# A change to a kernel

A Trainium2 kernel in Tile. Each change is traced through the code before it is run; then its result is given, and at the end why.

## The inputs

From the reference program:

~~~python
D_MODEL = 1024
BATCH = 1
SEQ = 256
DEPTH = 2
CONV_CH = D_MODEL // 2
CONV_WIDTH = 31
DIFF_QK_DIM = 64
DIFF_V_DIM = 2 * DIFF_QK_DIM
DIFF_HEADS = D_MODEL // 256
MOBA_HEAD_DIM = 64
MOBA_HEADS = D_MODEL // 128
MOBA_BLOCK = 256
MOBA_TOPK = 3
MOBA_Q_CHUNK = 32
ATTN_Q_BLOCK = 128
D_FF = 4 * D_MODEL
ROPE_THETA = 10000.0
N_BRANCHES = 3
LN_EPS = 1e-5
NEG = -1e30
DEEPNORM_ALPHA = (2.0 * DEPTH) ** 0.25
DEEPNORM_BETA = (8.0 * DEPTH) ** -0.25
COLS_CONV = 2 * CONV_CH
COLS_DIFF_QK = 2 * DIFF_HEADS * DIFF_QK_DIM
COLS_DIFF_V = DIFF_HEADS * DIFF_V_DIM
COLS_MOBA = MOBA_HEADS * MOBA_HEAD_DIM
COLS_GATE = N_BRANCHES * D_MODEL
IN_COLS = COLS_CONV + 2 * COLS_DIFF_QK + COLS_DIFF_V + 3 * COLS_MOBA + COLS_GATE
DEPTH_2 = 1
N_HEADS = 8
HEAD_DIM = 64
ATTN_WIDTH = N_HEADS * HEAD_DIM
KV_RANK = 128
IDX_HEADS = 8
IDX_DIM = 64
TOPK_MAX = 256
Q_BLOCK = 128
CHUNK = 128
GMLP_GROUPS = 4
GMLP_GROUP_DIM = 128
GMLP_WIDTH = GMLP_GROUPS * GMLP_GROUP_DIM
NUM_BUCKETS = 32
def setup_inputs(seed=0):
    out = dict(first_inputs(seed))
    for name, value in second_inputs(seed + 1).items():
        if name != "x":
            out[name + "_2"] = value
    return out
def setup_inputs(seed=0):
    import zlib
    import numpy as np
    out = dict(_drawn_inputs(seed))
    spreads = {}
    factors = {'b_gate': 5.037,
     'conv_b': 4.14,
     'conv_ln_g': 10.295,
     'conv_ln_b': 4.185,
     'lam_q1': 5.681,
     'lam_k1': 2.8,
     'lam_q2': 3.899,
     'lam_k2': 5.542,
     'diff_subln_g': 4.717,
     'b_ff1': 3.237,
     'kv_norm_g_2': 64.0,
     'ln_v_g_2': 162.52,
     'ln_v_b_2': 63.808,
     'b_spatial_2': 143.972,
     'norm1_g_2': 3.248,
     'norm2_g_2': 16.386,
     'router_group_b_2': 20.917,
     'router_expert_b_2': 50.815,
     'final_norm_g_2': 200.0,
     'rel_bias_2': 5.256}
    for name, (base, spread) in spreads.items():
        noise = np.random.default_rng([zlib.crc32(name.encode()), seed]).standard_normal(out[name].shape)
        drawn = base * np.exp(spread * noise) if base else spread * noise
        out[name] = __import__('jax').numpy.asarray(drawn.astype(out[name].dtype))
    for name, factor in factors.items():
        out[name] = (out[name] * factor).astype(out[name].dtype)
    return out
~~~

## The kernel

This version passes the check below. Parts that the changes do not touch are left out, as marked.

~~~python
import math
from contextlib import ExitStack
import numpy as np
import concourse.bass as bass
import concourse.tile as tile
from concourse import mybir
from concourse._compat import with_exitstack
F32 = mybir.dt.float32
F32R = mybir.dt.float32r
BF16 = mybir.dt.bfloat16
I32 = mybir.dt.int32
AF = mybir.ActivationFunctionType
OP = mybir.AluOpType
AX = mybir.AxisListType.X
PSUM = bass.MemoryType.PSUM
T = 256
D = 1024
DEPTH = 2
NEG = -1e30
ALPHA = (2.0 * DEPTH) ** 0.25
CAP = 64
NE = 32
def _tm(w):
    k, n = w.shape
    kk = 2048 // n
    return [w[i * kk * 128:(i + 1) * kk * 128].reshape(kk, 128, n).transpose(1, 0, 2).reshape(128, 2048)
            for i in range(k // (128 * kk))]
def _fm(w):
    k, n = w.shape
    nk = k // 128
    nt = 2048 // (nk * 128)
    out = []
    for i in range(n // (128 * nt)):
        b = w[:, i * nt * 128:(i + 1) * nt * 128].reshape(nk, 128, nt, 128)
        out.append(b.transpose(1, 2, 0, 3).reshape(128, 2048))
    return out
def _rope_perm():
    cols = []
    for bank in range(2):
        for half in range(2):
            for m in range(4):
                base = (bank * 4 + m) * 64 + half * 32
                cols.extend(range(base, base + 32))
    return np.array(cols)
_O1 = dict(ca=0, cg=512, dq=1024, dk=1536, dv=2048, mq=2560, mk=3072, mv=3584, g=4096)
_O2 = dict(q=0, ckv=512, qi=640, ki=1152, wi=1216, u=1224, v=1736, ga=2248, gb=3272)
def _stream(p):
    rp = _rope_perm()
    units = []
    def put(pieces):
        for i in range(0, len(pieces), 2):
            units.append(np.concatenate(pieces[i:i + 2], axis=1))
    for l in range(DEPTH):
        w = p["w_in"][l]
# ... lines 55 to 68 left out
        for i in range(9):
            if i < 8:
                put((_fm if i else _tm)(f1[:, i * 512:(i + 1) * 512]))
            if i:
                put(_tm(f2[(i - 1) * 512:i * 512]))
# ... lines 74 to 87 left out
    for u in units:
        _UNITS.append((off, u.shape[1] // 1024))
        off += u.size
    return np.concatenate([u.reshape(-1) for u in units])
_UNITS = []
def _experts(p):
    g, u, d = (p[k][0] for k in ("w_gate_2", "w_up_2", "w_down_2"))
    gu = np.concatenate([g.reshape(NE, 8, 128, 256), u.reshape(NE, 8, 128, 256)], axis=3)
    gu = gu.transpose(0, 2, 1, 3).reshape(NE, 128, 4096)
    dn = d.reshape(NE // 2, 2, 2, 128, 1024).transpose(0, 3, 1, 2, 4).reshape(NE // 2, 128, 4096)
    return gu, dn
_COLS = {}
def _colpack(p, second):
    parts, off = [], 0
    def put(name, a):
        nonlocal off
        full = np.zeros((128, a.shape[1]), np.float32)
        full[:a.shape[0]] = a
        parts.append(full)
        _COLS[name] = off
        off += a.shape[1]
    fm = lambda v: v.reshape(-1, 128).T
    for l in range(0 if second else DEPTH):
        put(f"bg{l}", fm(p["b_gate"][l]))
        put(f"cw{l}", p["conv_w"][l][:, 0].reshape(31, 4, 128).transpose(2, 1, 0).reshape(128, 124))
# ... lines 113 to 116 left out
        put(f"bf1{l}", fm(p["b_ff1"][l]))
    if not second:
        put("rel", p["rel_bias_2"])
        return np.concatenate(parts, axis=1)
    put("wuk", p["w_uk_2"][0].reshape(128, 512))
    put("wuv", p["w_uv_2"][0].reshape(128, 512))
    put("wsp", p["w_spatial_2"][0].transpose(2, 0, 1).reshape(128, 512))
    rw = np.concatenate([p["router_group_w_2"][0], p["router_expert_w_2"][0]], axis=1)
    put("rw", rw.reshape(8, 128, 36).transpose(1, 0, 2).reshape(128, 288))
# ... lines 126 to 128 left out
_SECOND = ("kvg", "rb", "rw", "wuk", "wuv", "wsp")
_ROWS = {}
def _rowpack(p):
    parts, off = [], 0
    def put(name, a):
        nonlocal off
        parts.append(a.reshape(-1))
        _ROWS[name] = (off, a.size)
        off += a.size
# ... lines 138 to 151 left out
def _t5_bucket(n):
    nf = np.maximum(n, 1).astype(np.float32)
    large = 16 + (np.log(nf / np.float32(16)) / np.float32(np.log(8.0)) * np.float32(16)).astype(np.int32)
    return np.where(n < 16, n, np.minimum(large, 31))
_CONS = {}
def _constpack():
    parts, off = [], 0
    def put(name, a):
        nonlocal off
        full = np.zeros((128, a.shape[1]), np.float32)
        full[:a.shape[0]] = a
        parts.append(full)
        _CONS[name] = off
        off += a.shape[1]
    put("id", np.eye(128, dtype=np.float32))
    i = np.arange(128)
    put("mneg", np.where(i[None, :] > i[:, None], np.float32(NEG), np.float32(0)))
    put("tri", (i[:, None] < i[None, :]).astype(np.float32))
    put("tril", (i[:, None] <= i[None, :]).astype(np.float32))
    pos = np.arange(T, dtype=np.float32)
    inv = (np.float32(10000.0) ** (-np.arange(0, 64, 2, dtype=np.float32) / np.float32(64))).astype(np.float32)
    ang = (pos[:, None] * inv[None, :]).astype(np.float32)
    cos, sin = np.cos(ang).T, np.sin(ang).T
    put("cos", np.tile(cos, (4, 1)).astype(np.float32))
    put("sin", np.tile(sin, (4, 1)).astype(np.float32))
    put("iota", np.tile(np.arange(64, dtype=np.float32)[None], (128, 1)))
    put("desc", np.tile((64 - np.arange(32, dtype=np.float32))[None], (128, 1)))
    m = np.arange(384)
    buck = _t5_bucket(np.maximum(255 - m, 0))
    put("buck", (np.arange(32)[:, None] == buck[None, :]).astype(np.float32))
    return np.concatenate(parts, axis=1)
def _pack(inputs):
    p = {k: np.asarray(v) for k, v in inputs.items()}
    x = p["x"][0]
    gu, dn = _experts(p)
    return {
        "ws": _stream(p),
        "wgu": gu,
        "wdn": dn,
        "cols": _colpack(p, False),
        "cols2": _colpack(p, True),
        "rows": _rowpack(p),
        "cons": _constpack(),
        "xt": x.reshape(2, 128, D).transpose(1, 0, 2).reshape(128, 2048),
        "xf": x.T.reshape(8, 128, T).transpose(1, 0, 2).reshape(128, 2048),
    }
@with_exitstack
def net_kernel(ctx: ExitStack, tc: tile.TileContext, ws, wgu, wdn, cols, cols2, rows, cons, xt, xf, out, dbg=None):
    nc = tc.nc
    V, S, G, PE, SP = nc.vector, nc.scalar, nc.gpsimd, nc.tensor, nc.sync
    dbg = dbg or (lambda name, ap: None)
    cp = ctx.enter_context(tc.tile_pool(name="cp", bufs=1))
    wrp = ctx.enter_context(tc.tile_pool(name="wrp", bufs=3))
    sp = ctx.enter_context(tc.tile_pool(name="sp", bufs=2))
    early = ExitStack()
    wsp = early.enter_context(tc.tile_pool(name="wsp", bufs=5))
    bp = early.enter_context(tc.tile_pool(name="bp", bufs=1))
    pools = {"u": early.enter_context(tc.tile_pool(name="up", bufs=17))}
    pp = ctx.enter_context(tc.tile_pool(name="pp", bufs=2, space=PSUM))
    def U(name, dt=F32):
        return pools["u"].tile([128, 1024], dt, tag="u", name=name)
    def B(name, tag, dt=F32):
        return pp.tile([128, 512], dt, tag="tm" if tag == "tm" else "w", name=name, bufs=4)
    def sm(name, n, dt=F32, bufs=None):
        size, nb = next(c for c in ((96, 16), (384, 8), (512, 6)) if n <= c[0])
        t = sp.tile([128, size], dt, tag=f"s{size}", name=name, bufs=nb)
        return t[:, :n]
    CW, NW = cons.shape[1], cols.shape[1]
    ct = cp.tile([128, CW], F32, name="ct")
    pt = bp.tile([128, NW], F32, name="pt")
    X0 = [U("x0"), U("x0")]
    wt = cp.tile([128, 1], F32, name="wt")
    G.memset(wt, 0.0)
    S.activation(wt, wt, AF.Tanh)
    def con(name, n):
        return ct[:, _CONS[name]:_CONS[name] + n]
    par2 = []
    def col(name, i=0, n=1):
        o = _COLS[name] + i
        if name in _SECOND:
            t = par2[o // 1024]
            return t[:, o % 1024:o % 1024 + n]
        return pt[:, o:o + n]
    ident = con("id", 128)
    identb = cp.tile([128, 128], BF16, name="identb")
    mneg3 = bp.tile([128, 384], BF16, name="mneg3")
    expo = cp.tile([128, 16], F32, name="expo")
    epsd = cp.tile([128, 2], F32, name="epsd")
    def row(name, tile_ap=None):
        o, n = _ROWS[name]
        t = U("row") if tile_ap is None else tile_ap
        SP.dma_start(t[:, :n], bass.AP(tensor=rows.tensor, offset=rows.offset + o, ap=[[0, 128], [1, n]]))
        return t[:, :n]
    def rstd(var, eps, n, scale=None):
        a = sm("rs_a", 16)
        if scale is None:
            V.tensor_scalar(a[:, :n], var, eps, None, op0=OP.add)
        else:
            V.tensor_scalar(a[:, :n], var, scale, eps, op0=OP.mult, op1=OP.add)
        r = sm("rs_r", 16, bufs=4)
        G.tensor_tensor(r[:, :n], a[:, :n], expo[:, :n], op=OP.pow)
        return r[:, :n]
    def rstd_rows(ss, eps):
        r = sm("rs_r", 16)
        G.tensor_tensor(r[:, 1:2], ss, epsd[:, 0:1] if eps == 1e-5 else epsd[:, 1:2], op=OP.add)
        G.tensor_tensor(r[:, 0:1], r[:, 1:2], expo[:, 0:1], op=OP.pow)
        return r[:, 0:1]
    def row32(name):
        r = row(name)
        S.activation(r, r, AF.Copy, scale=32.0)
        return r
    sources = [(bass.AP(tensor=ws.tensor, offset=ws.offset + o, ap=[[n * 1024, 128], [1, n * 1024]]), n)
               for o, n in _UNITS]
    ND = len(sources)
    for p in range(NE // 2):
        sources += [(wgu[2 * p], 4), (wgu[2 * p + 1], 4), (wdn[p], 4)]
    qmap = [(u, r) for u in range(ND) for r in range(sources[u][1])]
    raws, quarts, last_low = {}, {}, []
    LA = 2
    NX = 5
    def load(u):
        if u < len(sources) and u not in raws:
            n = sources[u][1]
            pool = pools["x"] if u >= ND and (u - ND) % (3 + NX) > 2 else wrp
            t = pool.tile([128, 4096], F32, tag="raw", name="raw")
            if u > 1:
                SP.dma_start(t[:, :n * 1024], sources[u][0])
            else:
                for r in range(n):
                    if u == 0 and r % 2 == 0:
                        SP.dma_start(X0[r // 2], xf[:, r * 512:(r + 2) * 512])
                    SP.dma_start(t[:, r * 1024:(r + 1) * 1024], sources[u][0][:, r * 1024:(r + 1) * 1024])
            if u == 1:
                SP.dma_start(ct, cons)
                SP.dma_start(pt, cols)
            raws[u] = t
    def ahead(u):
        for i in range(u + 1):
            if i < ND + 3 or "x" in pools:
                load(i)
    def split(q):
        if q in quarts or q >= len(qmap):
            return
        u, r = qmap[q]
        ahead(u)
        raw = raws[u][:, r * 1024:(r + 1) * 1024]
        wh = wsp.tile([128, 1024], F32R, tag="wh", name="wh")
        wl = wsp.tile([128, 1024], F32R, tag="wl", name="wl")
        S.activation(wh, raw, AF.Copy)
        i = V.tensor_tensor(wl, raw, wh.bitcast(F32), op=OP.subtract)
        if q == 3:
            last_low.append(i)
        quarts[q] = (wh, wl)
    state = {"q": 0}
    def quarter():
        q = state["q"]
        state["q"] += 1
        ahead(qmap[q][0] + 2)
        for i in range(LA + 1):
            split(q + i)
        return quarts.pop(q)
    def expert_raw(i):
        ahead(ND + i + 2 + NX)
        return raws[ND + i]
    def split2(h, l, src, scale=None):
        if scale is None:
            S.activation(h, src, AF.Copy)
            V.tensor_tensor(l, src, h.bitcast(F32), op=OP.subtract)
        else:
            S.activation(h, src, AF.Copy, scale=scale)
            V.scalar_tensor_tensor(l, src, scale, h.bitcast(F32), op0=OP.mult, op1=OP.subtract)
    class FM:
        def __init__(self, n, name):
            self.H = [U(name + "h", F32R) for _ in range(n)]
            self.L = [U(name + "l", F32R) for _ in range(n)]
        def h(self, k):
            return self.H[k // 4][:, (k % 4) * 256:(k % 4 + 1) * 256]
        def l(self, k):
            return self.L[k // 4][:, (k % 4) * 256:(k % 4 + 1) * 256]
    def mm3(o, lh, ll, rh, rl, first, last):
        PE.matmul(o, lh, rh, start=first, stop=False)
        PE.matmul(o, lh, rl, start=False, stop=False)
        PE.matmul(o, ll, rh, start=False, stop=last)
    def dense_fm(x, nt, nk, done, side=None):
        per = 1024 // (nk * 128)
        bank = None
        for q in range(nt // per):
            wh, wl = quarter()
            for j in range(per):
                n = q * per + j
                if n % 2 == 0:
                    bank = B("fm", "fm")
                o = bank[:, (n % 2) * 256:(n % 2 + 1) * 256]
                for k in range(nk):
                    c = (j * nk + k) * 128
                    mm3(o, wh[:, c:c + 128], wl[:, c:c + 128], x.h(k), x.l(k), k == 0, k == nk - 1)
                if n % 2 == 1 or n == nt - 1:
                    done(bank, n // 2)
            if side:
                side()
    def tm_tile(x, banks, t, k, wh, wl, first, last):
        s = slice(t * 128, (t + 1) * 128)
        for j, b in enumerate(banks):
            c = slice(j * 512, (j + 1) * 512)
            PE.matmul(b, x.h(k)[:, s], wh[:, c], start=first, stop=False)
            PE.matmul(b, x.h(k)[:, s], wl[:, c], start=False, stop=False)
            PE.matmul(b, x.l(k)[:, s], wh[:, c], start=False, stop=last)
    def dense_v(x, done, side=None, tags="tm", late=None):
        banks = [B("tm", tags), B("tm", tags)]
        qs = [quarter() for _ in range(4)]
        def go(t, ks, which, first, last):
            s = slice(t * 128, (t + 1) * 128)
            for i, k in enumerate(ks):
                c = slice((k % 2) * 512, (k % 2 + 1) * 512)
                for j, (xl, wl) in enumerate(which):
                    PE.matmul(banks[t], (x.l(k) if xl else x.h(k))[:, s], qs[k // 2][wl][:, c],
                              start=first and i + j == 0,
                              stop=last and i == len(ks) - 1 and j == len(which) - 1)
        lo, hi = range(4), range(4, 8)
        if late is None:
            for k in range(8):
                for t in range(2):
                    go(t, [k], [(0, 0), (0, 1), (1, 0)], k == 0, k == 7)
                if side and k in (3, 5):
                    side()
            done(banks[0], 0)
# ... lines 378 to 393 left out
    def dense_rows(x, banks, k0, nk, first, done=None):
        hold = 4 if done else 0
        qs = []
        for k in range(nk):
            w = quarter()
            if k < nk - hold:
                for t in range(2):
                    tm_tile(x, banks[t], t, k0 + k, w[0], w[1], first and k == 0, False)
            else:
                qs.append((k, w))
                tm_tile(x, banks[0], 0, k0 + k, w[0], w[1], first and k == 0, k == nk - 1)
        if done:
            done(0)
            for k, w in qs:
                tm_tile(x, banks[1], 1, k0 + k, w[0], w[1], first and k == 0, k == nk - 1)
            return done(1)
    def norm_rows(z, eps, sums, g, b):
# ... lines 411 to 413 left out
        if sums is None:
            S.activation(dump, z, AF.Square, accum_out=ss)
            r = rstd_rows(ss, eps)
            V.scalar_tensor_tensor(y, z, r, g, op0=OP.mult, op1=OP.mult)
        else:
            nm = sm("nnm", 1)
            V.tensor_scalar(nm, sums[:, 0:1], sums[:, 1:2], -1.0 / D, op0=OP.add, op1=OP.mult)
# ... lines 421 to 425 left out
    def to_fm(xn, t, x, full=None):
        for h in range(2):
            ps = B("tr", "at")
            for kk in range(4):
                k = 4 * h + kk
                src = xn[:, k * 128:(k + 1) * 128] if full is None else xn[h][:, kk * 128:(kk + 1) * 128]
                PE.transpose(ps[:, kk * 128:(kk + 1) * 128], src, ident)
            p3 = ps.rearrange("p (k t) -> p k t", k=4)
            at = lambda a: a.rearrange("p (k t) -> p k t", k=4)[:, :, t * 128:(t + 1) * 128]
            if full is not None:
                if h:
                    V.tensor_copy(at(full[h]), p3)
                else:
                    S.activation(at(full[h]), p3, AF.Copy)
            else:
                split2(at(x.H[h]), at(x.L[h]), p3)
    def scores(qr, kr, m):
        ps = B("sc", "tm")
        pb, c = (m % 2) * 64, (m // 2) * 256
        q = qr[pb:pb + 64, c:c + 256]
        k = kr[pb:pb + 64, c:c + 256]
        PE.matmul(ps[:, 0:128], q[:, 0:128], k[:, 0:128], start=True, stop=False)
        PE.matmul(ps[:, 0:128], identb, mneg3[:, 0:128], start=False, stop=True)
        PE.matmul(ps[:, 128:384], q[:, 128:256], k, start=True, stop=False)
        PE.matmul(ps[:, 128:384], identb, mneg3[:, 128:384], start=False, stop=True)
        return ps
    def softmax(src, sums):
        nm = sm("nm", 2, bufs=4)
        V.tensor_reduce(nm[:, 0:1], src[:, 0:128], AX, OP.max, negate=True)
        V.tensor_reduce(nm[:, 1:2], src[:, 128:384], AX, OP.max, negate=True)
        p = sm("pexp", 384, bufs=4)
        S.activation(p[:, 0:128], src[:, 0:128], AF.Exp, bias=nm[:, 0:1], accum_out=sums[:, 0:1])
        S.activation(p[:, 128:384], src[:, 128:384], AF.Exp, bias=nm[:, 1:2], accum_out=sums[:, 1:2])
        return p
    def probs_t(a):
        ps = B("pt", "at")
        PE.transpose(ps[:, 0:128], a[:, 0:128], ident)
        PE.transpose(ps[:, 128:256], a[:, 128:256], ident)
        PE.transpose(ps[:, 256:384], a[:, 256:384], ident)
        at = sm("aT", 384)
        S.activation(at, ps[:, 0:384], AF.Copy)
        return at
    def pv_fm(o, pb, at, v0, v1):
        PE.matmul(o[pb:pb + 64, 0:128], v0, at[:, 0:128], start=True, stop=True)
        PE.matmul(o[pb:pb + 64, 128:256], v0, at[:, 128:256], start=True, stop=False)
        PE.matmul(o[pb:pb + 64, 128:256], v1, at[:, 256:384], start=False, stop=True)
    def rope_done(dst, cosn, sinn):
        rr = {}
        def f(bank, i):
# ... lines 475 to 486 left out
            if i == 1:
                r4 = rr["t"].rearrange("p (b a t) -> p b a t", b=2, a=2)
                d4 = dst.rearrange("p (b j t) -> p b j t", b=2, j=2)
                for m in range(4):
                    for half in range(2):
                        po = (m % 2) * 64 + half * 32
                        SP.dma_start(d4[po:po + 32, :, m // 2, :], r4[32 * m:32 * m + 32, :, half, :])
        return f
    side_jobs = []
    attn_jobs = []
    def step(jobs):
        if jobs:
            try:
                next(jobs[0])
            except StopIteration:
                jobs.pop(0)
    def pump_attn(n=1):
        for _ in range(n):
            step(attn_jobs)
    def pump(n=1):
        for _ in range(n):
            step(side_jobs)
            step(attn_jobs)
            step(attn_jobs)
    RATES = dict(dq=(0, 2), dk=(3, 0), mv=(2, 4), mq=(0, 4), mk=(2, 2), g1=(2, 4), yb=(2, 4), g2=(2, 4),
                 yc=(0, 4), g0=(2, 4))
    due = [0, 0]
    def pace(name):
        def f():
            for i, jobs in enumerate((side_jobs, attn_jobs)):
                due[i] += RATES[name][i]
                while due[i] >= 2:
                    due[i] -= 2
                    step(jobs)
        return f
    def two(*jobs):
        jobs = list(jobs)
        while jobs:
            for j in list(jobs):
                try:
                    next(j)
                except StopIteration:
                    jobs.remove(j)
                yield
    def drain():
        while side_jobs:
            step(side_jobs)
        while attn_jobs:
            step(attn_jobs)
    cosq = bp.tile([128, 256], F32, name="cosq")
    sinq = bp.tile([128, 256], F32, name="sinq")
    bgh = bp.tile([128, 48], F32, name="bgh")
    clh = bp.tile([128, 16], F32, name="clh")
    lam = bp.tile([128, 2], F32, name="lam")
    sgc = bp.tile([128, 2], F32, name="sgc")
    hpad = bp.tile([128, 4, 286], F32, name="hpad")
# ... lines 543 to 581 left out
    R = [None, None]
    X = FM(2, "x")
    ahead(1)
    for h in range(2):
        V.tensor_copy(X.H[h], X0[h])
# ... lines 587 to 590 left out
    for l in range(DEPTH):
# ... lines 592 to 594 left out
        def take_v(dst):
            def f(bank, t):
                S.activation(dst[:, t * 512:(t + 1) * 512], bank, AF.Copy)
            return f
# ... lines 599 to 661 left out
        def take_a(bank, i):
            S.activation(asb[:, i * 512:(i + 1) * 512], bank, AF.Copy, scale=0.5)
        def take_g(bank, i):
            th = sm("cth", 512)
            S.activation(th, bank, AF.Tanh, scale=0.5)
            V.scalar_tensor_tensor(hpad[:, 2 * i:2 * i + 2, 30:286], th.rearrange("p (a t) -> p a t", a=2), 1.0,
                                   asb[:, i * 512:(i + 1) * 512].rearrange("p (a t) -> p a t", a=2),
                                   op0=OP.add, op1=OP.mult)
        dense_fm(x, 4, 8, take_a)
        dense_fm(x, 4, 8, take_g)
        def conv_job(l=l, ya=ya):
# ... lines 673 to 682 left out
            for t in range(2):
                ps = B("ct", "at")
                for c in range(4):
                    PE.transpose(ps[:, c * 128:(c + 1) * 128],
                                 acc[:, c * 256 + t * 128:c * 256 + (t + 1) * 128], ident)
                st = sm("cst", 6)
                V.bn_stats(st, ps)
                mv = sm("cmv", 2)
                V.bn_aggr(mv, st)
                r = rstd(mv[:, 1:2], 1e-5, 1)
                V.tensor_scalar(cn[:, t * 512:(t + 1) * 512], ps, mv[:, 0:1], r, op0=OP.subtract, op1=OP.mult)
                yield
            for hp in range(2):
# ... lines 696 to 712 left out
                yield
        side_jobs.append(conv_job())
        dense_fm(x, 4, 8, rope_done(dq, cosq, sinq), pace("dq"))
        dense_fm(x, 4, 8, rope_done(dk, cosk, sink), pace("dk"))
        attn_jobs.append(two(diff_job(0), diff_job(1)))
        dense_v(x, take_v(vm), pace("mv"))
        mq, mk = U("mq"), U("mk")
# ... lines 720 to 722 left out
        def moba_job(part, mq=mq, mk=mk, vm=vm, yc=yc, obm=obm):
            for h in range(part, 8, 2):
# ... lines 725 to 743 left out
                yield
        attn_jobs.append(two(moba_job(0), moba_job(1)))
        m = [U("m"), U("m")]
        M = None
        for bi, (br, y) in enumerate(((1, yb), (2, yc), (0, ya))):
            gt = [U("gt"), U("gt")]
            def take_gate(bank, i, gt=gt, br=br):
                for a in range(2):
                    n = 2 * i + a
                    S.activation(gt[n // 4][:, (n % 4) * 256:(n % 4 + 1) * 256], bank[:, a * 256:(a + 1) * 256],
                                 AF.Tanh, scale=0.5, bias=bgh[:, l * 24 + br * 8 + n:l * 24 + br * 8 + n + 1])
            dense_fm(x, 8, 8, take_gate, pace(("g1", "g2", "g0")[bi]))
            if bi < 2:
                while len(attn_jobs) > 1 - bi:
                    pump_attn()
            else:
                drain()
                M = FM(2, "M")
            def take_y(bank, i, gt=gt, bi=bi):
                g = gt[i // 2][:, (i % 2) * 512:(i % 2 + 1) * 512]
                d = m[i // 2][:, (i % 2) * 512:(i % 2 + 1) * 512]
                if bi == 0:
                    V.scalar_tensor_tensor(d, g, 1.0, bank, op0=OP.add, op1=OP.mult)
                else:
                    V.scalar_tensor_tensor(g, g, 1.0, bank, op0=OP.add, op1=OP.mult)
                    V.tensor_tensor(d, d, g, op=OP.add)
                if bi == 2:
                    s = slice((i % 2) * 512, (i % 2 + 1) * 512)
                    split2(M.H[i // 2][:, s], M.L[i // 2][:, s], d, scale=0.5)
            dense_fm(y, 8, 4, take_y, pace(("yb", "yc", "yc")[bi]))
        banks = [[B("acc", "tm") for _ in range(2)] for _ in range(2)]
        if l == 0:
            R = [U("r"), U("r")]
            for t in range(2):
                SP.dma_start(R[t], xt[:, t * 1024:(t + 1) * 1024])
        X = FM(2, "x")
        g1, b1, bf = row32(f"l1g{l}"), row(f"l1b{l}"), row(f"bf2{l}")
# ... lines 781 to 788 left out
            def rest():
                to_fm(xn, t, X)
                R[t] = U("r")
                G.tensor_tensor(R[t], xn, bf, op=OP.add)
# ... lines 793 to 799 left out
        for i in range(9):
            if i < 8:
                nh = FM(1, "hid")
                def take_h(bank, j, nh=nh, i=i):
                    r = sm("hr", 512)
                    for a in range(2):
                        n = i * 4 + 2 * j + a
                        S.activation(r[:, a * 256:(a + 1) * 256], bank[:, a * 256:(a + 1) * 256], AF.Relu,
                                     bias=col(f"bf1{l}", n))
                    V.tensor_tensor(r, r, r, op=OP.mult)
                    s = slice(j * 512, (j + 1) * 512)
                    split2(nh.H[0][:, s], nh.L[0][:, s], r)
                if i == 0:
                    pre = U("pre")
                    def take_pre(bank, t, pre=pre):
                        S.activation(pre[:, t * 512:(t + 1) * 512], bank, AF.Copy)
                    dense_v(X, take_pre, tags="w", late=late)
                    for j in range(2):
# ... lines 818 to 822 left out
                        take_h(bank, j)
                else:
                    dense_fm(X, 4, 8, take_h)
            if i and i < 8:
                dense_rows(hid, banks, 0, 4, i == 1)
            if i < 8:
                hid = nh
        last = l == DEPTH - 1
        if last:
            par2.extend([U("p2a"), U("p2b")])
            SP.dma_start(par2[0], cols2[:, 0:1024])
            SP.dma_start(par2[1][:, :cols2.shape[1] - 1024], cols2[:, 1024:])
        X = FM(2, "x")
        g2, b2 = row32(f"l2g{l}"), row(f"l2b{l}")
        n1r = row32("n1g") if last else None
        def ln2(t, banks=banks, X=X, R=R, g2=g2, b2=b2, n1r=n1r):
            z, zs = U("z"), sm("zs", 2)
            for h in range(2):
                c = slice(h * 512, (h + 1) * 512)
                V.scalar_tensor_tensor(z[:, c], R[t][:, c], ALPHA, banks[t][h], op0=OP.mult, op1=OP.add,
                                       accum_out=zs[:, h:h + 1])
            R[t] = norm_rows(z, 1e-5, zs, g2, b2)
            xn = R[t] if n1r is None else norm_rows(R[t], 1e-6, None, n1r, None)
            if t:
                return lambda: to_fm(xn, t, X)
            to_fm(xn, t, X)
# ... lines 849 to 851 left out
    wsm = U("wsm")
    V.tensor_tensor(wsm[:, 0:512].rearrange("p (g i) -> p g i", g=4), col("wsp", 0, 512).rearrange("p (g i) -> p g i", g=4),
                    con("tril", 128)[:, None, :].to_broadcast([128, 4, 128]), op=OP.mult)
    band = [U("band") for _ in range(2)]
    bandv = [b.rearrange("p (h c) -> p h c", c=128) for b in band]
    for part in range(2):
        S.dma_start(bandv[part], tabd[:, :, part * 128:(part + 1) * 128].rearrange("h p c -> p h c"))
    bandv.append(bandv[0])
    def gelu2(dst, src, n):
        a = sm("ge1", 512)[:, :n]
        b = sm("ge2", 512)[:, :n]
        S.activation(b, src, AF.Copy)
        S.activation(a, src, AF.Square)
        V.tensor_scalar(a, a, 0.044715, 1.0, op0=OP.mult, op1=OP.add)
        V.tensor_tensor(a, a, b, op=OP.mult)
        S.activation(a, a, AF.Tanh, scale=math.sqrt(2.0 / math.pi))
        V.scalar_tensor_tensor(dst, a, 1.0, b, op0=OP.add, op1=OP.mult)
    lvg, lvb, bsr = row("lvg"), row("lvb"), row("bs")
    vn = U("vn")
    def take_gv(bank, t):
        v = sm("gv", 512)
        gelu2(v, bank, 512)
        st = sm("cst", 6)
        V.bn_stats(st, v)
        mv = sm("cmv", 2)
        V.bn_aggr(mv, st)
        r = rstd(mv[:, 1:2], 1e-6, 1, scale=0.25)
        rh = sm("rh", 1)
# ... lines 880 to 886 left out
    witm = cp.tile([128, 16], F32, name="witm")
    Kh, v2 = U("Kh"), U("v2")
    def take_ck(bank, i):
        S.activation(ckf, bank[:, 0:256], AF.Copy)
        S.activation(kif[0:64], bank[0:64, 256:512], AF.Copy)
        S.activation(kif[64:128], bank[0:64, 256:512], AF.Copy)
        S.activation(wif[64:72], bank[64:72, 256:512], AF.Copy)
    dense_fm(x, 2, 8, take_ck)
    def ckv_job():
        ps = B("ck", "at")
# ... lines 897 to 910 left out
        ps = B("ck", "at")
# ... lines 912 to 921 left out
        for t in range(2):
# ... lines 923 to 925 left out
            yield
    side_jobs.append(ckv_job())
    qif, qf = U("qif"), U("qf")
    selm = bp.tile([128, 384], BF16, name="selm")
    def take_to(dst, scale=1.0):
        def f(bank, i):
            S.activation(dst[:, i * 512:(i + 1) * 512], bank, AF.Copy, scale=scale)
        return f
    dense_fm(x, 4, 8, take_to(qif), lambda: pump(2))
    drain()
    def index_job():
        acc = U("iacc")[:, :384]
        for h in range(8):
# ... lines 939 to 946 left out
            for t, cc in ((0, slice(0, 128)), (1, slice(128, 384))):
                w = witm[:, t * 8 + h:t * 8 + h + 1]
                if h == 0:
                    V.tensor_scalar(acc[:, cc], rl[:, cc], w, None, op0=OP.mult)
                else:
                    V.scalar_tensor_tensor(acc[:, cc], rl[:, cc], w, acc[:, cc], op0=OP.mult, op1=OP.add)
            yield
# ... lines 954 to 963 left out
        yield
    side_jobs.append(index_job())
    dense_fm(x, 4, 8, take_to(qf, 0.125), lambda: pump(3))
    uf = U("uf")
    def take_u(bank, i):
        gelu2(uf[:, i * 512:(i + 1) * 512], bank, 512)
# ... lines 970 to 1021 left out
    side_jobs.insert(0, gmlp_job())
    side_jobs.append(attn2_job())
    m = [U("m"), U("m")]
    for bi, y in enumerate((yb2, ya2)):
        gt = [U("gt"), U("gt")]
        def take_gate2(bank, i, gt=gt):
            S.activation(gt[i // 2][:, (i % 2) * 512:(i % 2 + 1) * 512], bank, AF.Tanh, scale=0.5)
        dense_fm(x, 8, 8, take_gate2, lambda: pump(4))
        if bi == 1:
            drain()
            M = FM(2, "M")
        def take_y2(bank, i, gt=gt, bi=bi):
            g = gt[i // 2][:, (i % 2) * 512:(i % 2 + 1) * 512]
            d = m[i // 2][:, (i % 2) * 512:(i % 2 + 1) * 512]
            if bi == 0:
                V.scalar_tensor_tensor(d, g, 1.0, bank, op0=OP.add, op1=OP.mult)
            else:
                V.scalar_tensor_tensor(g, g, 1.0, bank, op0=OP.add, op1=OP.mult)
                V.tensor_tensor(d, d, g, op=OP.add)
                s = slice((i % 2) * 512, (i % 2 + 1) * 512)
                split2(M.H[i // 2][:, s], M.L[i // 2][:, s], d, scale=0.5)
        dense_fm(y, 8, 4, take_y2, lambda: pump(4) if bi == 0 else None)
    banks = [[B("acc", "tm") for _ in range(2)] for _ in range(2)]
    n2r = row32("n2g")
# ... lines 1046 to 1074 left out
    arena, used = cp.tile([128, 900], F32, name="arena"), [0]
    def tiny(name, n=64):
        o = used[0]
        used[0] += n
        return arena[:, o:o + n]
    def b32(ap, n):
        return ap[:, :, None].to_broadcast([128, 2, n])
    def first_max(vals, n, name):
        mx = tiny(name + "m", 2)
        V.tensor_reduce(mx, vals, AX, OP.max)
        c = tiny(name + "c", 2 * n).rearrange("p (t c) -> p t c", t=2)
        V.tensor_tensor(c, vals, b32(mx, n), op=OP.is_equal)
        V.tensor_tensor(c, c, con("desc", n)[:, None, :].to_broadcast([128, 2, n]), op=OP.mult)
        m2 = tiny(name + "n", 2)
        V.tensor_reduce(m2, c, AX, OP.max)
        oh = tiny(name + "o", 2 * n).rearrange("p (t c) -> p t c", t=2)
        V.tensor_tensor(oh, c, b32(m2, n), op=OP.is_equal)
        return mx, oh
# ... lines 1093 to 1109 left out
    V.tensor_tensor(dd, m2, m1, op=OP.subtract)
    S.activation(dd, dd, AF.Exp)
    den = tiny("den", 2)
    V.scalar_tensor_tensor(den, dd, 1.0, gs, op0=OP.add, op1=OP.mult)
    c1, c2 = tiny("c1", 2), tiny("c2", 2)
    V.reciprocal(c1, den)
    V.tensor_tensor(c2, c1, dd, op=OP.mult)
    comb = tiny("comb", 64).rearrange("p (t c) -> p t c", t=2)
    cb2 = tiny("cb2", 64).rearrange("p (t c) -> p t c", t=2)
    V.tensor_tensor(comb, o1, b32(c1, 32), op=OP.mult)
    V.tensor_tensor(cb2, o2, b32(c2, 32), op=OP.mult)
    V.tensor_tensor(comb, comb, cb2, op=OP.add)
    sel = tiny("sel", 64).rearrange("p (t c) -> p t c", t=2)
    V.tensor_tensor(sel, o1, o2, op=OP.add)
    selb = cp.tile([128, 64], BF16, name="selb").rearrange("p (t c) -> p t c", t=2)
    V.tensor_copy(selb, sel)
    trib = cp.tile([128, 128], BF16, name="trib")
    V.tensor_copy(trib, con("tri", 128))
    oneb = cp.tile([128, 128], BF16, name="oneb")
    V.memset(oneb, 1.0)
    psn = B("pos", "at")
    PE.matmul(psn[:, 0:32], trib, selb[:, 0], start=True, stop=True)
    PE.matmul(psn[:, 32:64], trib, selb[:, 1], start=True, stop=False)
    PE.matmul(psn[:, 32:64], oneb, selb[:, 0], start=False, stop=True)
    PE.matmul(psn[:, 64:96], oneb, selb[:, 0], start=True, stop=False)
    PE.matmul(psn[:, 64:96], oneb, selb[:, 1], start=False, stop=True)
    pos = psn[:, 0:64].rearrange("p (t c) -> p t c", t=2)
    posm = tiny("posm", 64).rearrange("p (t c) -> p t c", t=2)
    V.scalar_tensor_tensor(posm, pos, 1.0, sel, op0=OP.add, op1=OP.mult)
    V.tensor_scalar(posm, posm, -1.0, None, op0=OP.add)
    cov = cp.tile([128, 64], F32, name="cov").rearrange("p (t c) -> p t c", t=2)
    V.scalar_tensor_tensor(cov, pos, float(CAP), comb, op0=OP.is_ge, op1=OP.mult)
    cmax = tiny("cmax", 1)
    V.tensor_reduce(cmax, psn[:, 64:96], AX, OP.max)
    cmi = cp.tile([128, 1], I32, name="cmi")
    V.tensor_copy(cmi, cmax)
    cparts = cp.tile([128, 2, 3, 32], BF16, name="cparts")
    ch = tiny("ch", 64).rearrange("p (t c) -> p t c", t=2)
    V.tensor_scalar(ch, comb, 0.5, None, op0=OP.mult)
    for i in range(3):
        V.tensor_copy(cparts[:, :, i, :], ch)
        if i < 2:
            V.tensor_tensor(ch, ch, cparts[:, :, i, :], op=OP.subtract)
    early.close()
    pools["x"] = ctx.enter_context(tc.tile_pool(name="wrx", bufs=NX, reuse_waits="tile"))
    pools["u"] = ctx.enter_context(tc.tile_pool(name="up2", bufs=9, reuse_waits="tile"))
    ahead(ND + 2 + NX)
    hH = [U("hH", F32R), U("hH", F32R)]
    hL = [U("hL", F32R), U("hL", F32R)]
    for t in range(2):
        for h in range(2):
            s = slice(h * 512, (h + 1) * 512)
            split2(hH[t][:, s], hL[t][:, s], hm[t][h])
    def gather(g):
        sr = sm("sr", 512, F32R)
        for t in range(2):
            V.tensor_tensor(sr[:, t * 256:(t + 1) * 256].rearrange("p (e s) -> p e s", e=4),
                            con("iota", 64)[:, None, :].to_broadcast([128, 4, 64]),
                            posm[:, t, g * 4:(g + 1) * 4][:, :, None].to_broadcast([128, 4, 64]), op=OP.is_equal)
        sb = sm("sb", 512, BF16)
        G.tensor_copy(sb, sr.bitcast(F32))
        xg = [U("xg"), U("xg")]
        for k2 in range(4):
            ps = B("ga", "at")
            for kk in range(2):
                c = slice((k2 * 2 + kk) * 128, (k2 * 2 + kk + 1) * 128)
                o = ps[:, kk * 256:(kk + 1) * 256]
                for t in range(2):
                    PE.matmul(o, hH[t][:, c], sr[:, t * 256:(t + 1) * 256], start=t == 0, stop=False)
                    PE.matmul(o, hL[t][:, c], sr[:, t * 256:(t + 1) * 256], start=False, stop=t == 1)
            dst = xg[k2 // 2][:, (k2 % 2) * 512:(k2 % 2 + 1) * 512]
            if k2 % 2:
                V.tensor_copy(dst, ps)
            else:
                S.activation(dst, ps, AF.Copy)
            yield
        pc = B("cs", "at")
        for p2 in range(2):
            for t in range(2):
                PE.matmul(pc[:, p2 * 6:(p2 + 1) * 6], sb[:, t * 256 + p2 * 128:t * 256 + (p2 + 1) * 128],
                          cparts[:, t, :, g * 4 + p2 * 2:g * 4 + p2 * 2 + 2], start=t == 0, stop=t == 1)
        cs = sm("cs", 2)
        for a in range(2):
            V.tensor_reduce(cs[a * 64:(a + 1) * 64, :],
                            pc[a * 64:(a + 1) * 64, 0:12].rearrange("p (q i a) -> p q a i", q=2, a=2)[:, :, a, :],
                            AX, OP.add)
        pst = B("pst", "at", BF16)
        for p2 in range(2):
            for t in range(2):
                PE.transpose(pst[:, p2 * 256 + t * 128:p2 * 256 + (t + 1) * 128],
                             sb[:, t * 256 + p2 * 128:t * 256 + (p2 + 1) * 128], identb)
        st = sm("st", 512, F32R)
        S.activation(st, pst, AF.Copy)
        G_[g] = (xg, cs, st)
    NP = NE // 2
    G_, HF = {}, {}
    def gate_up(p):
        xg, cs, st = G_[p // 2]
        p2 = p % 2
        w = [expert_raw(3 * p), expert_raw(3 * p + 1)]
        ps = B("gu", "fm")
        for k in range(8):
            for a in range(2):
                c = (k % 4) * 256 + (p2 * 2 + a) * 64
                PE.matmul(ps[a * 64:(a + 1) * 64], xg[k // 4][:, c:c + 64], w[a][:, k * 512:(k + 1) * 512],
                          start=k == 0, stop=k == 7)
            if k % 2:
                pump()
        th = sm("mth", 256)
        S.activation(th, ps[:, 0:256], AF.Tanh, scale=0.5)
        V.scalar_tensor_tensor(th, th, 1.0, ps[:, 0:256], op0=OP.add, op1=OP.mult)
        V.scalar_tensor_tensor(th, th, cs[:, p2:p2 + 1], ps[:, 256:512], op0=OP.mult, op1=OP.mult)
        HF[p] = th
    def turn(p):
        th = HF[p]
        ps = B("ht", "at")
        for c in range(2):
            PE.transpose(ps[:, c * 128:(c + 1) * 128], th[:, c * 128:(c + 1) * 128], ident)
        hf = sm("hf", 256)
        S.activation(hf, ps[:, 0:256], AF.Copy)
        HF[p] = hf
    def down(p):
        w, hf, st = expert_raw(3 * p + 2), HF.pop(p), G_[p // 2][2]
        for half in range(2):
            ps = B("dn", "fm")
            for c in range(2):
                for a in range(2):
                    o = (2 * a + c) * 1024 + half * 512
                    PE.matmul(ps[a * 64:(a + 1) * 64], hf[:, c * 128 + a * 64:c * 128 + (a + 1) * 64], w[:, o:o + 512],
                              start=c == 0, stop=c == 1)
            oh, ol = sm("oh", 512, F32R), sm("ol", 512, F32R)
            split2(oh, ol, ps)
            for t in range(2):
                lh = st[:, (p % 2) * 256 + t * 128:(p % 2) * 256 + (t + 1) * 128]
                PE.matmul(yb4[t][half], lh, oh, start=False, stop=False)
                PE.matmul(yb4[t][half], lh, ol, start=False, stop=p == NP - 1)
    side_jobs.append(gather(0))
    drain()
    fr = row32("fng")
    for p in range(NP):
        if p % 2 == 1 and p + 1 < NP:
            side_jobs.append(gather(p // 2 + 1))
        gate_up(p)
        drain()
        if p:
            down(p - 1)
        turn(p)
    down(NP - 1)
    rv = nc.values_load(cmi[0:1, 0:1], min_val=0, max_val=T)
    with tc.If(rv >= CAP + 1):
        pso = B("cvt", "at")
        for t in range(2):
            PE.transpose(pso[0:32, t * 128:(t + 1) * 128], cov[:, t, :], ident)
        cvt = sm("cvt", 256)
        V.tensor_copy(cvt[0:32], pso[0:32, 0:256])
        hF = [U("hF"), U("hF")]
        for t in range(2):
            h2 = U("h2")
            V.tensor_tensor(h2, hH[t].bitcast(F32), hL[t].bitcast(F32), op=OP.add)
            for h in range(2):
                ps = B("tr", "at")
                for kk in range(4):
                    PE.transpose(ps[:, kk * 128:(kk + 1) * 128], h2[:, (h * 4 + kk) * 128:(h * 4 + kk + 1) * 128], ident)
                V.tensor_copy(hF[h].rearrange("p (k t) -> p k t", k=4)[:, :, t * 128:(t + 1) * 128],
                              ps.rearrange("p (k t) -> p k t", k=4))
        covd = tc.dram_tile([32, 256], F32, name="covd")
        SP.dma_start(covd[:, :], cvt[0:32])
        with tc.For_i(0, NE // 2, 1) as i:
            wd = wrp.tile([128, 4096], F32, tag="raw", name="wdo")
            SP.dma_start(wd, wdn[bass.ds(i, 1)].rearrange("o p c -> p (o c)"))
            for a in range(2):
                w = wrp.tile([128, 4096], F32, tag="raw", name="wgo")
                SP.dma_start(w, wgu[bass.ds(i * 2 + a, 1)].rearrange("o p c -> p (o c)"))
                ce = sm("ce", 2)
                with nc.allow_non_contiguous_dma(reason="one column"):
                    SP.dma_start(ce, covd[bass.ds(i * 2 + a, 1)].rearrange("o (t p) -> p (o t)", p=128))
                psg, psu = B("ovg", "fm"), B("ovu", "fm")
                for f in range(2):
                    for dst, o in ((psg, 0), (psu, 256)):
                        for k in range(8):
                            PE.matmul(dst[:, f * 256:(f + 1) * 256],
                                      w[:, k * 512 + o + f * 128:k * 512 + o + (f + 1) * 128],
                                      hF[k // 4][:, (k % 4) * 256:(k % 4 + 1) * 256], start=k == 0, stop=k == 7)
                th = sm("oth", 512)
                S.activation(th, psg, AF.Tanh, scale=0.5)
                V.scalar_tensor_tensor(th, th, 1.0, psg, op0=OP.add, op1=OP.mult)
                V.scalar_tensor_tensor(th, th, 0.5, psu, op0=OP.mult, op1=OP.mult)
                for t in range(2):
                    for half in range(2):
                        ps = B("ovd", "at")
                        for c in range(2):
                            o = (2 * a + c) * 1024 + half * 512
                            PE.matmul(ps, th[:, c * 256 + t * 128:c * 256 + (t + 1) * 128], wd[:, o:o + 512],
                                      start=c == 0, stop=c == 1)
                        th2 = sm("otd", 512)
                        S.activation(th2, ps, AF.Copy, scale=ce[:, t:t + 1])
                        V.tensor_tensor(yb4[t][half], th2, yb4[t][half], op=OP.add)
    for t in range(2):
        ss = sm("fss", 3)
# ... lines 1309 to 1312 left out
        for h in range(2):
            c = slice(h * 512, (h + 1) * 512)
            y = sm("yout", 512)
            V.scalar_tensor_tensor(y, yb4[t][h], r, fr[:, c], op0=OP.mult, op1=OP.mult)
            (SP if h else S).dma_start(out[0, t * 128:(t + 1) * 128, c], y)
def kernel(**inputs):
    import concourse.bacc as _bacc
# ... lines 1320 to 1323 left out
    for name, a in packed.items():
        a = np.ascontiguousarray(a)
        arrays[f"in_{name}"] = a
        args.append(nc.dram_tensor(f"in_{name}", a.shape, mybir.dt.from_np(a.dtype), kind="ExternalInput").ap())
    args.append(nc.dram_tensor("out_0", (1, T, D), F32, kind="ExternalOutput").ap())
# ... lines 1329 to 1333 left out
~~~

## The check

Each version is built for the chip and then run in the instruction-level simulator with its race detector on. The run must end, and the outputs must be finite and agree with the reference within bounds. A version can fail by a data race, a semaphore race, a deadlock, NaN or inf, wrong values, a read of memory that it has not written, or a refusal by the build. The simulator fills memory that was never written with NaN and refuses most reads of bytes that still belong to an earlier tile. Tile gives a tile its slot at its first write; tiles of one tag take their slots in the order in which the code first writes them, while other ready work may be reordered; a deadlock over slots is found when the kernel is built.

## Change 1, to the kernel above

~~~diff
--- before.py
+++ after.py
@@ -203,13 +203,12 @@
     cp = ctx.enter_context(tc.tile_pool(name="cp", bufs=1))
     wrp = ctx.enter_context(tc.tile_pool(name="wrp", bufs=3))
     sp = ctx.enter_context(tc.tile_pool(name="sp", bufs=2))
-    early = ExitStack()
-    wsp = early.enter_context(tc.tile_pool(name="wsp", bufs=5))
-    bp = early.enter_context(tc.tile_pool(name="bp", bufs=1))
-    pools = {"u": early.enter_context(tc.tile_pool(name="up", bufs=17))}
+    wsp = ctx.enter_context(tc.tile_pool(name="wsp", bufs=5))
+    bp = ctx.enter_context(tc.tile_pool(name="bp", bufs=1))
+    up = ctx.enter_context(tc.tile_pool(name="up", bufs=17))
     pp = ctx.enter_context(tc.tile_pool(name="pp", bufs=2, space=PSUM))
     def U(name, dt=F32):
-        return pools["u"].tile([128, 1024], dt, tag="u", name=name)
+        return up.tile([128, 1024], dt, tag="u", name=name)
     def B(name, tag, dt=F32):
         return pp.tile([128, 512], dt, tag="tm" if tag == "tm" else "w", name=name, bufs=4)
     def sm(name, n, dt=F32, bufs=None):
@@ -263,17 +262,14 @@
     sources = [(bass.AP(tensor=ws.tensor, offset=ws.offset + o, ap=[[n * 1024, 128], [1, n * 1024]]), n)
                for o, n in _UNITS]
     ND = len(sources)
-    for p in range(NE // 2):
-        sources += [(wgu[2 * p], 4), (wgu[2 * p + 1], 4), (wdn[p], 4)]
     qmap = [(u, r) for u in range(ND) for r in range(sources[u][1])]
     raws, quarts, last_low = {}, {}, []
     LA = 2
-    NX = 5
+    NU0, NU1 = 3, 5
     def load(u):
-        if u < len(sources) and u not in raws:
+        if u < ND and u not in raws:
             n = sources[u][1]
-            pool = pools["x"] if u >= ND and (u - ND) % (3 + NX) > 2 else wrp
-            t = pool.tile([128, 4096], F32, tag="raw", name="raw")
+            t = wrp.tile([128, 4096], F32, tag="raw", name="raw")
             if u > 1:
                 SP.dma_start(t[:, :n * 1024], sources[u][0])
             else:
@@ -287,8 +283,7 @@
             raws[u] = t
     def ahead(u):
         for i in range(u + 1):
-            if i < ND + 3 or "x" in pools:
-                load(i)
+            load(i)
     def split(q):
         if q in quarts or q >= len(qmap):
             return
@@ -307,12 +302,31 @@
         q = state["q"]
         state["q"] += 1
         ahead(qmap[q][0] + 2)
+        if qmap[q][0] + 2 >= ND:
+            ahead_x(4 * (qmap[q][0] + 3 - ND))
         for i in range(LA + 1):
             split(q + i)
         return quarts.pop(q)
-    def expert_raw(i):
-        ahead(ND + i + 2 + NX)
-        return raws[ND + i]
+    xsrc = []
+    for p in range(NE // 2):
+        xsrc += [wgu[2 * p + a][:, r * 1024:(r + 1) * 1024] for r in range(4) for a in range(2)]
+        xsrc += [wdn[p][:, r * 1024:(r + 1) * 1024] for r in range(4)]
+    ring = ["r"] * 12 + ["u"] * NU0 + ["wh", "wl"] * 5 + ["u"] * NU1
+    xq = []
+    def ahead_x(n):
+        while len(xq) < min(n, len(xsrc)):
+            i = len(xq)
+            j = i % len(ring)
+            if ring[j] == "r":
+                if j % 4 == 0:
+                    state["raw"] = wrp.tile([128, 4096], F32, tag="raw", name="rawx")
+                t = state["raw"][:, (j % 4) * 1024:(j % 4 + 1) * 1024]
+            elif ring[j] == "u":
+                t = U("rawx")
+            else:
+                t = wsp.tile([128, 1024], F32, tag=ring[j], name="rawx")
+            SP.dma_start(t, xsrc[i])
+            xq.append(t)
     def split2(h, l, src, scale=None):
         if scale is None:
             S.activation(h, src, AF.Copy)
@@ -1150,10 +1164,6 @@
         V.tensor_copy(cparts[:, :, i, :], ch)
         if i < 2:
             V.tensor_tensor(ch, ch, cparts[:, :, i, :], op=OP.subtract)
-    early.close()
-    pools["x"] = ctx.enter_context(tc.tile_pool(name="wrx", bufs=NX, reuse_waits="tile"))
-    pools["u"] = ctx.enter_context(tc.tile_pool(name="up2", bufs=9, reuse_waits="tile"))
-    ahead(ND + 2 + NX)
     hH = [U("hH", F32R), U("hH", F32R)]
     hL = [U("hL", F32R), U("hL", F32R)]
     for t in range(2):
@@ -1206,12 +1216,13 @@
     def gate_up(p):
         xg, cs, st = G_[p // 2]
         p2 = p % 2
-        w = [expert_raw(3 * p), expert_raw(3 * p + 1)]
+        ahead_x(12 * p + len(ring))
         ps = B("gu", "fm")
         for k in range(8):
             for a in range(2):
                 c = (k % 4) * 256 + (p2 * 2 + a) * 64
-                PE.matmul(ps[a * 64:(a + 1) * 64], xg[k // 4][:, c:c + 64], w[a][:, k * 512:(k + 1) * 512],
+                PE.matmul(ps[a * 64:(a + 1) * 64], xg[k // 4][:, c:c + 64],
+                          xq[12 * p + k // 2 * 2 + a][:, (k % 2) * 512:(k % 2 + 1) * 512],
                           start=k == 0, stop=k == 7)
             if k % 2:
                 pump()
@@ -1229,13 +1240,13 @@
         S.activation(hf, ps[:, 0:256], AF.Copy)
         HF[p] = hf
     def down(p):
-        w, hf, st = expert_raw(3 * p + 2), HF.pop(p), G_[p // 2][2]
+        hf, st = HF.pop(p), G_[p // 2][2]
         for half in range(2):
             ps = B("dn", "fm")
             for c in range(2):
                 for a in range(2):
-                    o = (2 * a + c) * 1024 + half * 512
-                    PE.matmul(ps[a * 64:(a + 1) * 64], hf[:, c * 128 + a * 64:c * 128 + (a + 1) * 64], w[:, o:o + 512],
+                    PE.matmul(ps[a * 64:(a + 1) * 64], hf[:, c * 128 + a * 64:c * 128 + (a + 1) * 64],
+                              xq[12 * p + 8 + 2 * a + c][:, half * 512:(half + 1) * 512],
                               start=c == 0, stop=c == 1)
             oh, ol = sm("oh", 512, F32R), sm("ol", 512, F32R)
             split2(oh, ol, ps)
~~~

### Trace

**1. The diff, hunk by hunk.**
- Pools: `early` goes. `wsp`, `bp` and `up` (tag `u`, 17 slots of 4 KiB) live to the end, and `U` always draws from `up`.
- `sources` holds only stream units, and `load`/`ahead` lose the expert branch and the `pools["x"]` choice. `NU0, NU1 = 3, 5`.
- `quarter()` calls `ahead_x` near the end of the stream.
- New `xsrc` (12 pieces of [128,1024] per pair), `ring`, `xq` and `ahead_x`. Pieces go into quarters of `wrp` raw tiles, `u` tiles and `wh`/`wl` tiles typed F32.
- `early.close()`, `wrx`, `up2` and `ahead(ND + 2 + NX)` go.
- `gate_up` calls `ahead_x(12 * p + len(ring))` and reads `xq[12p + k//2*2 + a]`. `down` reads `xq[12p + 8 + 2a + c]`.

**2. Piece indices.** Do the pieces carry the same columns as before? Gate-up order is `for r in range(4) for a in range(2)`, so the index is 2r+a. Old columns `k*512` sit in r = k//2 at offset (k%2)*512. k=0 gives piece a at 0, k=3 gives 2+a at 512, k=7 gives 6+a at 512. For down, old `(2a+c)*1024 + half*512` is piece 8+2a+c at half*512. All match. The last request is 12*15+30 = 210, capped by `len(xsrc)` = 192, and `down(15)` reads at most 191.

**3. Names and types.** `ahead_x` and `ring` are defined after `quarter`, but the first `quarter()` call comes later, inside the layers. Matmul operands `xg` and `xq` are both F32, as `xg` and `w` were. The F32 tile under tag `wh` has the same 4096 bytes per partition as the F32R tile. `wrp` gets a new tile at j = 0, 4, 8, each before its quarters are used.

**4. Stream end.** Can an early `rawx` take a raw slot that a split still needs? At unit ND-2, `ahead_x(4)` writes one raw tile. Units ND-2 and ND-1 hold two of three slots, and ND-3 has had all its splits traced. At unit ND-1, `ahead_x(8)` writes a second raw tile, which takes ND-2's slot. The splits of ND-2 precede it. No cycle here.

**5. Space.** The permanent pools were all open together before `early.close()` in the old code, and what followed it (`wrx` 80 KiB, `up2` 36 KiB) is gone. There is no growth.

**6. Ring period.** `ring` has 12+3+10+5 = 30 entries. The `u` entries are j = 12, 13, 14 and 25..29. The `u` tag is shared with `hH`, `hL` (4 tiles), `fr` (1) and the `xg` pairs. Constant holders: 5, since `hH`/`hL` feed every later gather and `fr` is read at the end.

Is a count of 5 + 8 ring tiles + 2 xg pairs = 17 ever exceeded or misordered? That needs a run by hand.

**7. p = 0 and p = 1.** `gather(0)` writes xg0, then `fr`. By `gate_up(0)` pieces 0..29 are requested, with `u` pieces 12-14 and 25-29: 5+2+8 = 15. At p=1, pieces 30..41 are all `r`. `gather(1)` writes xg1 during the pumps: 17. It fits exactly.

**8. p = 2 to 4.**
- p=2 requests 42..53, with `u` 42, 43, 44. Pieces 12-14 were read by `gate_up(1)` (12..19), so they are released.
- p=3 requests 54..65, with `u` 55..59. Pieces 25-29 were read by `gate_up(2)` (24..31). `gather(2)` writes xg2, and xg0 is released by then. Holders are 5+8+4 = 17.
- p=4 requests 66..77, with `u` 72, 73, 74. Holders are 5, xg2 (2), 44 (waits for `down(3)`) and 55..59. That is 13, and three more makes 16. No wait is circular.

**9. p = 5.** `gather(3)` is appended first, then `gate_up(5)` calls `ahead_x(90)` before any pump. It requests 78..89, of which `u` pieces are 85..89. Who still holds `u`?
- 5 constant tiles.
- Pieces 56, 57, 58, 59: ring j = 26..29, and they are 12*4+8..11, so `down(4)` reads them. `down(4)` is traced in iteration p=5 after `gate_up(5)` and `drain()`.
- Pieces 72, 73, 74: read by `gate_up(6)`, which covers 72..79.
- xg2: 2, until `gate_up(5)` ends.

That is 14 held. 85, 86 and 87 take the three free slots. 88 and 89 wait.

**10. Does finishing `gate_up(5)` resolve it?** It reads 60..67, all `r` entries (j = 0..7), already requested. Once its matmuls finish, xg2 frees two slots, and 88 and 89, which precede xg3 in first-write order, take them. The tag now holds 5+4+3+5 = 17. xg3 gets none. This is one point where the 30-piece period assumption of step 6 breaks: the new load runs beside the old piece that `down(p-1)` has not yet read.

**11. Can `down(4)` run ahead to free 56..59?** Its inputs are ready, so reordering is the possible escape. Its output is `B("dn", "fm")`, tag `w`, 4 banks, first written in code order. Before it come `gu(5)`, then ga0..ga3, `pc` and `pst` from `gather(3)`, which `drain()` completes before `down(p - 1)`. ga0 is released only after `S.activation(dst, ps, AF.Copy)` into xg3[0], which has no slot. ga1 also feeds xg3[0]; ga2 and ga3 feed xg3[1]. Even with `gu(5)` released, ga0..ga3 fill the four banks and `pc` cannot be first written, so neither can `dn`. The alternatives for freeing `u` are 72-74 via `gate_up(6)`, whose `gu` bank is later still, and 85..89, read later again. The chain closes: xg3 needs a `u` slot, released by `down(4)`, which needs a `w` bank, behind `pc`, behind ga0, behind xg3.

**12. Remaining tags.** The `tm` banks are held by `yb4` and offer no escape, since `B` maps every other tag to `w`. `wh`/`wl` pieces and raw tiles wait only for earlier readers and add no cycle of their own. `_rowpack` and the `norm_rows` lines are partly left out; any further live `u` tile would only lower the free count.

**13. Weighing.** Data layout, types and space close cleanly. The decisive place is iteration p=5: 17 `u` slots held by tiles whose readers come after `gather(3)`, while `gather(3)` needs two. It depends on counts and tag order, not on timing, so a slot cycle found when the kernel is built is the forecast, ahead of any simulated run.

Verdict before the run: it deadlocks (chance of passing: 6 in 100).

### Result

The version deadlocked.

~~~text
DeadlockException: Deadlock detected!
Tile cs_11744 (needed by I-11745, InstMatmult from kernel.py::1199) is waiting for a slot of tag 'w' of pool 'pp' (bufs=4); all of that tag's slots are held by ga_11688, ga_11702, ga_11716, ga_11730.
Tile xg_11686 (needed by I-11697, InstActivation from kernel.py::1194) is waiting for a slot of tag 'u' of pool 'up' (bufs=17); all of that tag's slots are held by hH_11098, hH_11099, hL_11100, hL_11101, rawx_11451, rawx_11453, rawx_11455, rawx_11457, rawx_11588, rawx_11590, rawx_11592, rawx_11666, rawx_11668, rawx_11670, rawx_11672, rawx_11674, row_11172.
Tile rawx_11800 (needed by I-11801, InstDMACopy from kernel.py::328) is waiting for a slot of tag 'raw' of pool 'wrp' (bufs=3); all of that tag's slots are held by rawx_11583, rawx_11790, rawx_11795.
Tile rawx_11863 (needed by I-11864, InstDMACopy from kernel.py::328) is waiting for a slot of tag 'wh' of pool 'wsp' (bufs=5); all of that tag's slots are held by rawx_11594, rawx_11598, rawx_11654, rawx_11658, rawx_11662.
Tile rawx_11865 (needed by I-11866, InstDMACopy from kernel.py::328) is waiting for a slot of tag 'wl' of pool 'wsp' (bufs=5); all of that tag's slots are held by rawx_11596, rawx_11652, rawx_11656, rawx_11660, rawx_11664.
If the tiles on a line above must be live at the same time, raise bufs= for their tag or give some of them another tag.
  line 1340, in kernel: with tile.TileContext(nc) as tc:
~~~

## Trying a fix

Steps 9 to 11 found it: tag 'u' of 'up' has bufs=17 held by four hH/hL, one row, twelve rawx (56..59, 72..74, 85..89), so xg_11686 waits; four ga banks then stop cs_11744. `ahead_x(12 * p + len(ring))` asks four pieces too early, before `down(p - 1)` reads.

~~~diff
--- before.py
+++ after.py
@@ -1217,5 +1217,5 @@
         xg, cs, st = G_[p // 2]
         p2 = p % 2
-        ahead_x(12 * p + len(ring))
+        ahead_x(12 * p + len(ring) - 4)
         ps = B("gu", "fm")
         for k in range(8):
~~~

Requests now end at 12p+25, whose ring predecessor 12p-5 was read by `gate_up(p-1)`. At most eight ring tiles hold 'u': five constants, eight pieces and two xg pairs make exactly 17. A raw tile at 12p+24 still waits for a reader traced after its request, `gate_up(p)` or `down(p-1)`, when p is 3, 8 or 13, but `gather` needs no raw slot. No space is added. The exact fit and an unseen race after the build remain the risks. Chance of passing: 77 in 100.

The patched version passed the check.

The run confirms the cap: with it the build ends, the outputs agree and the race detector stays quiet (the patched version was not run on a chip). The patch cures the slot cycle for the check. It gives up four pieces of prefetch depth, which are asked for only at the next `gate_up`. The fit of 17 leaves no spare `u` slot during a gather inside the loop over `p`. The other call, in `quarter()`, asks for at most eight pieces, all of them quarters of raw tiles, so it needs no mending.

## Why change 1 failed

The rule, stated with the check, is that tiles of one tag are first written in code order. In straight code that is sure to work where each tile can take a slot from a tile whose readers are all traced earlier. A reader traced later also serves, as long as it does not itself wait in any way, directly or through any tag, behind the tile that needs the slot. Before the change no prefetched expert weight shared a tag with the working tiles of the loop: expert weights lay in `wrp` and `wrx` under tag `raw`, and `up2` with bufs=9 served `hH`, `hL`, `fr` and two `xg` pairs, so prefetch could not take their slots.

On a chip. The build stops while the instructions are being ordered, so no program exists and nothing reaches a chip.

The trace in hindsight. The forecast was right, by the real cause. Steps 9 to 11 decide it and hold. Step 12's "wait only for earlier readers" is false. At p = 3 the raw tile that starts at piece 60 finds the three raw slots held by the tiles that start at 30, 34 and 38, whose last readers, `gate_up(3)` and `down(2)`, are traced after that request; the patched version keeps this wait and passes. Its "The `tm` banks are held by `yb4`" rests on left-out lines, but `dn` uses tag `w` anyway. The result settles that no hidden `u` tile was live in that list, and that reordering gave no escape.

To carry over. When prefetched pieces share a slot tag with working tiles, count the slots at each iteration of the ring against readers traced later in the loop. Then check whether those readers wait for another tag, here the PSUM banks, behind the tile that finds no slot.
